# A change to a kernel

A Trainium2 kernel in raw Bass. Each change is traced through the code before it is run; then its result is given, and at the end why.

## The inputs

From the reference program:

~~~python
D_MODEL = 2048
BATCH = 1
SEQ = 256
DEPTH = 2
CHUNK = 64
Q_BLOCK = 128
MLA_HEADS = 8
MLA_Q_RANK = 512
MLA_KV_RANK = 512
MLA_NOPE = 128
MLA_ROPE = 64
MLA_V = 128
ROPE_THETA = 10000.0
GLA_HEADS = 4
GLA_DK = 128
GLA_DV = 256
GLA_GATE_RANK = 16
GLA_GATE_NORM = 16.0
SGU_BLOCK = 128
SGU_DFF = 2 * D_MODEL
SGU_HALF = SGU_DFF // 2
SGU_GROUPS = 16
SGU_GROUP_DIM = SGU_HALF // SGU_GROUPS
N_EXPERTS = 16
N_GROUPS = 4
EXPERTS_PER_GROUP = N_EXPERTS // N_GROUPS
GROUP_SCORE_K = 2
TOP_K = 2
D_EXPERT = 512
ALPHA = (2.0 * DEPTH) ** 0.25
BETA = (8.0 * DEPTH) ** -0.25
EPS = 1e-6
N_EVEN = (DEPTH + 1) // 2
N_ODD = DEPTH // 2
EVEN_WIDTHS = (MLA_Q_RANK, MLA_KV_RANK, MLA_ROPE,
               GLA_HEADS * GLA_DK, GLA_HEADS * GLA_DK, GLA_HEADS * GLA_DV,
               GLA_GATE_RANK, GLA_HEADS * GLA_DV)
EVEN_SPLITS = tuple(int(c) for c in np.cumsum(EVEN_WIDTHS)[:-1])
EVEN_IN = int(sum(EVEN_WIDTHS))
MIX_WIDTH = MLA_HEADS * MLA_V + GLA_HEADS * GLA_DV
~~~

The reference program's inputs, by name, type and shape:

~~~text
x: float32 [1, 256, 2048]
positions: int32 [1, 256]
ev_w_in: float32 [1, 2048, 4176]
ev_q_norm: float32 [1, 512]
ev_kv_norm: float32 [1, 512]
ev_w_uq: float32 [1, 512, 8, 192]
ev_w_ukv: float32 [1, 512, 8, 256]
ev_w_gk2: float32 [1, 16, 512]
ev_b_gk2: float32 [1, 512]
ev_gla_norm: float32 [1, 256]
ev_w_out: float32 [1, 2048, 2048]
od_w_in: float32 [1, 2048, 4096]
od_sgu_ln_g: float32 [1, 2048]
od_sgu_ln_b: float32 [1, 2048]
od_w_s: float32 [1, 16, 128, 128]
od_b_s: float32 [1, 16, 128]
od_w_out: float32 [1, 2048, 2048]
ln_mix_g: float32 [2, 2048]
ln_mix_b: float32 [2, 2048]
ln_ffn_g: float32 [2, 2048]
ln_ffn_b: float32 [2, 2048]
router_w: float32 [2048, 16]
router_b: float32 [16]
moe_w_gate: float32 [2, 16, 2048, 512]
moe_w_up: float32 [2, 16, 2048, 512]
moe_w_down: float32 [2, 16, 512, 2048]
~~~

## The kernel

This version passes the check below. Parts that the changes do not touch are left out, as marked.

~~~python
from contextlib import ExitStack
import numpy as np
import concourse.bass as bass
from concourse import mybir
ALU = mybir.AluOpType
ACT = mybir.ActivationFunctionType
AX_X = mybir.AxisListType.X
F32 = mybir.dt.float32
F32R = mybir.dt.float32r
I32 = mybir.dt.int32
P = 128
D = 2048
SEQ = 256
TT = SEQ // P
KT = D // P
NB = 512
NBLK = D // NB
DEPTH = 2
CHUNK = 64
HEADS, NOPE, ROPE, VD = 8, 128, 64, 128
HALF = ROPE // 2
RANK = 512
GH, GDK, GDV, GRANK = 4, 128, 256, 16
W_IN = 4176
CQ, CKV, KR, GQ, GK, GV, LR, GO = 0, 512, 1024, 1088, 1600, 2112, 3136, 3152
# ... lines 26 to 31 stand in the diff
FAR = 4096.0
C2PI_A, C2PI_B = 6.28125, 0.0019350051879882812
C2PI_C = 2 * np.pi - C2PI_A - C2PI_B
PI_IN = 3.1415925
ROUND = 12582912.0
IN0_FULL = 8
SB_IN0, SB_OUT0 = 0, 9
SB_MOE0 = SB_OUT0 + NBLK
SB_IN1 = SB_MOE0 + 3 * NEXP
SB_OUT1 = SB_IN1 + 8
SB_MOE1 = SB_OUT1 + NBLK
N_ATT_BLOCKS = 2
T_IN0, T_OUT0, T_R0, T_IN1, T_OUT1, T_R1 = range(0, 48, 8)
def land_block(sb):
# ... lines 46 to 53 stand in the diff
def constants():
    c = np.zeros((P, CW), np.float32)
    i = np.arange(P)
    def put(name, value):
        a, b = CONST[name]
        c[:, a:b] = value
    put("ident", np.eye(P))
    put("lower", i[:, None] < i[None, :])
    put("ones", 1.0)
    same = (i[:, None] // CHUNK) == (i[None, :] // CHUNK)
    put("suffix", ((i[:, None] > i[None, :]) & same) / 16.0)
    put("chunk_of", ((i[:, None] // CHUNK) == np.arange(2)[None, :]) / 16.0)
# ... lines 66 to 71 stand in the diff
FILLS = (
    [("gqT", t, "a") for t in range(TT)] + [("lrT", 0, "a")]
    + [("cqT", t, "v") for t in range(TT)] + [("ckvT", t, "v") for t in range(TT)]
    + [("krT", 0, "a")]
# ... lines 76 to 90 left out
    for _k, (_n, _i, _w) in enumerate([f for f in FILLS if f[2] == _who]):
        EMPTIED[(_n, _i)] = (_who, _k + 1)
def build(nc, A, out):
    with ExitStack() as ctx:
        def sem(name):
            return ctx.enter_context(nc.semaphore(name))
        at = [0]
        def sb(name, shape, dt=F32, offset=None):
            size = 4 * int(np.prod(shape[1:]))
            if offset is None:
                offset = at[0]
                at[0] += (size + 31) // 32 * 32
            return nc.alloc_sbuf_tensor_at(name, shape, dt, offset=base + offset)
        base = (nc.sbuf_base + 63) // 64 * 64
        w_land = sb("w_land", [P, 4, 4 * NB])
        split_at = at[0]
        w_hi = sb("w_hi", [P, 4, 4 * NB], F32R)
        w_lo = sb("w_lo", [P, 4, 4 * NB], F32R)
        X = sb("X", [P, TT, D])
        t_at = at[0]
        T_hi = sb("T_hi", [P, KT * SEQ], F32R)
        T_lo = sb("T_lo", [P, KT * SEQ], F32R)
        rows = sb("rows", [P, 2, D])
        const = sb("const", [P, CW])
        rw_hi = sb("rw_hi", [P, KT, NEXP], F32R)
# ... lines 116 to 125 stand in the diff
        x_hi = T_hi[:, :].rearrange("p (a d) -> p a d", a=TT)
        x_lo = T_lo[:, :].rearrange("p (a d) -> p a d", a=TT)
        def cst(name, n=P):
            a, b = CONST[name]
            return const[0:n, a:b]
        ident = cst("ident")
# ... lines 132 to 143 left out
        def over(name, shape, where=o):
            t = sb(name, shape, offset=where[0])
            where[0] += 4 * int(np.prod(shape[1:]))
            return t
# ... lines 148 to 169 left out
        rtmp = over("rtmp", [P, 2, HEADS, HALF], o2)
        assert o2[0] <= t_at + 2 * 4 * KT * SEQ
        o3 = [b_at]
        def moe_buf(name, shape, dt=F32):
            t = sb(name, shape, dt, offset=o3[0])
            o3[0] += (4 * int(np.prod(shape[1:])) + 31) // 32 * 32
# ... lines 176 to 202 stand in the diff
        stats = small[:, 0:TT * 4 * 6].rearrange("p (a n s) -> p a n s", a=TT, n=4)
        meanvar = small[:, 48:52].rearrange("p (a s) -> p a s", a=TT)
        inv_var = small[:, 52:54]
        rstd = small[:, 54:56]
        shift = small[:, 56:58]
        bank = [ctx.enter_context(nc.psum_tensor(f"bank{i}", [P, NB], F32)) for i in range(8)]
        const_in, x_in, rows_in, ws_in = sem("const_in"), sem("x_in"), sem("rows_in"), sem("ws_in")
# ... lines 210 to 225 left out
        logits_done, sigm_done, sel_ready, rank_done, rank_ready, flag_ready, x_scaled = (sem(n) for n in (
            "logits_done", "sigm_done", "sel_ready", "rank_done", "rank_ready", "flag_ready", "x_scaled"))
        sgu_filled, sgu_out, wsT_copied, wsT_ready, v_ready, moe_over = (sem(n) for n in (
            "sgu_filled", "sgu_out", "wsT_copied", "wsT_ready", "v_ready", "moe_over"))
        chain_a, chain_v = sem("chain_a"), sem("chain_v")
        class Stream:
            def __init__(self, tag):
# ... lines 233 to 242 stand in the diff
                self.pt_fill, self.pt_done = s("pt_fill"), s("pt_done")
                self.y_hi_done, self.y_lo_done, self.scat_fill = s("y_hi_done"), s("y_lo_done"), s("scat_fill")
                self.acc0_done, self.acc_done = s("acc0_done"), s("acc_done")
        main = Stream("")
        overflow = [Stream(f"over{layer}_") for layer in range(DEPTH)]
        landed = main.landed
        def ge(eng, s, value):
            if not (isinstance(value, int) and value <= 0):
                eng.wait_ge(s, value)
# ... lines 252 to 270 left out
        def hi(j, n=NB):
            return w_hi[:, j, 0:4 * n].rearrange("p (c n) -> p c n", c=4)
        def lo(j, n=NB):
            return w_lo[:, j, 0:4 * n].rearrange("p (c n) -> p c n", c=4)
# ... lines 275 to 287 left out
        def _(sp):
            sp.dma_start(X[:, 0, :], x_v[:, 0, :]).then_inc(x_in, 16)
            sp.dma_start(X[:, 1, :], x_v[:, 1, :]).then_inc(x_in, 16)
            def load(lb, j, src, s=main, n=NB):
                sp.dma_start(land(j, n), src).then_inc(s.landed[j], 16)
            for j in range(4):
# ... lines 294 to 304 stand in the diff
                [w_ukv[:, :, 0:4, 0:NOPE], w_ukv[:, :, 4:8, 0:NOPE], w_ukv[:, :, 0:4, NOPE:], w_ukv[:, :, 4:8, NOPE:]],
            )
# ... lines 307 to 313 stand in the diff
                        sp.dma_start(w_land[0:GRANK, 0, 0:NB], A["ev_w_gk2"][0]).then_inc(landed[0], 16)
                        sp.dma_start(w_land[GRANK:GRANK + 1, 0, 0:NB], A["ev_b_gk2"]).then_inc(bias_in, 16)
                        continue
                    src = att_units[b][j]
                    heads = src.shape[2]
                    sp.dma_start(w_land[:, j, :].rearrange("p (c h d) -> p c h d", c=4, h=heads), src) \
                        .then_inc(landed[j], 16)
            for b in range(NBLK):
                for j in range(4):
# ... lines 323 to 354 stand in the diff
            for k in range(TT * NBLK):
                a, n = k // NBLK, k % NBLK
                sp.wait_ge(x_ready, 3 * TT * NBLK + k + 1)
                sp.dma_start(out_v[:, a, n * NB:(n + 1) * NB], X[:, a, n * NB:(n + 1) * NB]).then_inc(out_stored, 16)
            sp.wait_ge(out_stored, 16 * TT * NBLK)
        @block.gpsimd
        def _(pool):
            for dst, src in ((const[:], A["const"]), (rw_land[:], A["router_w"].rearrange("(p t) e -> p t e", t=KT)),
# ... lines 363 to 367 left out
                pool.dma_start(dst, src, allow_slow_non_contiguous=True).then_inc(const_in, 16)
            def load_rows(g, b, n):
                if n:
# ... lines 371 to 394 stand in the diff
                        ins = pool.tensor_scalar(X[:, a, :], X[:, a, :], ALPHA, None, ALU.mult)
                    ins.then_inc(x_scaled, 1)
                over_experts(pool, body)
# ... lines 398 to 417 stand in the diff
        def _(pe):
            def three(dst, hi_l, lo_l, hi_r, lo_r, start, stop):
                pe.matmul(dst, hi_l, hi_r, start=start, stop=False)
                pe.matmul(dst, hi_l, lo_r, start=False, stop=False)
                return pe.matmul(dst, lo_l, hi_r, start=False, stop=stop)
            def transposes(t0, src, ready):
                for g in range(8):
# ... lines 425 to 427 left out
                        pe.wait_ge(t_low, t0 + g - 1)
                    for c in range(4):
                        ins = pe.transpose(bank[4 + g % 2][:, c * P:(c + 1) * P], src(a, 4 * q + c), ident)
# ... lines 431 to 437 stand in the diff
                            ins = three(bank[2 * pair + a][:, 0:n], xT_hi[:, t, a * P:(a + 1) * P],
                                        xT_lo[:, t, a * P:(a + 1) * P], hi(j, n)[:, c, :], lo(j, n)[:, c, :],
                                        t == 0, t == KT - 1)
                    ins.then_inc(main.used, 1)
            pe.wait_ge(const_in, 16 * 7)
# ... lines 443 to 570 left out
            for i in range(6):
# ... lines 572 to 576 left out
                for k in range(per):
                    h = h0 + k
                    dst = b[:, k * keys:(k + 1) * keys]
# ... lines 580 to 582 left out
            for i in range(6):
                b = begin("pT", i)
                pe.wait_ge(p_ready, 1 if i < 2 else 2)
                for k in range(4):
                    if i < 2:
                        src = S0[:, 4 * i + k, :]
                    else:
                        m = 4 * (i - 2) + k
                        src = S1[:, m // 2, (m % 2) * P:(m % 2 + 1) * P]
# ... lines 592 to 613 left out
            def route_tokens(layer):
# ... lines 615 to 639 left out
                sel = route[:, 15]
                for a in range(TT):
                    dst = bank[6][:, 64 + 32 * a:64 + 32 * a + NEXP]
                    if a:
                        pe.matmul(dst, cst("ones"), sel[:, 0, :], start=True, stop=False)
                    pe.matmul(dst, cst("lower"), sel[:, a, :], start=a == 0, stop=True)
# ... lines 646 to 662 stand in the diff
                for a in range(TT):
                    pe.matmul(bank[6 + a][:], placeT[:, a * P:(a + 1) * P], y_hi[:, half, :], start=True, stop=False)
# ... lines 665 to 727 stand in the diff
            pe.wait_ge(t_low, T_IN1 + 8)
            gemm_block(SB_IN1, 0)
            gemm_block(SB_IN1 + 1, 1)
            with pe.Fori(1, 4) as i:
# ... lines 732 to 741 left out
            pe.transpose(bank[6][:, 0:GROUPS], bs[:, :], const[0:GROUPS, 0:GROUPS]).then_inc(sgu_filled, 1)
# ... lines 743 to 759 left out
        def _(act):
            chain = Chain(act, chain_a)
            def split(sb, lb, s=main, n=NB, js=range(4)):
                for j in js:
                    act.wait_ge(s.landed[j], 16 * (lb + 1))
                    ge(act, s.used, 4 * (sb - 1) + j + 1)
                    act.copy(w_hi[:, j, 0:4 * n], w_land[:, j, 0:4 * n]).then_inc(s.hi_done, 1)
            def transposed(t0, dst):
                for g in range(8):
                    act.wait_ge(t_filled, t0 + g + 1)
                    act.copy(dst(g), bank[4 + g % 2][:].rearrange("p (c s) -> p c s", c=4)).then_inc(t_high, 1)
# ... lines 771 to 782 left out
            act.wait_ge(const_in, 16 * 7)
            act.copy(rw_hi[:], rw_land[:]).then_inc(rw_high, 1)
# ... lines 785 to 789 left out
            def in0_out(b, half, n=NB):
                act.wait_ge(main.used, 4 * b + 4)
                act.copy(H[:, 0, bass.ds(b * NB, n)], bank[2 * half][:, 0:n]).then_inc(gemm_out_a, 1)
# ... lines 793 to 850 left out
            for a in range(TT):
                v = H[:, a, GO:W_IN]
                act.activation(v, v, ACT.Silu).then_inc(go_silu, 1)
# ... lines 854 to 865 left out
            for i in range(6):
                b = filled("s", i)
                if i < 2:
                    dst = S0[:, 4 * i:4 * i + 4, :]
                else:
                    dst = S1[:, 2 * (i - 2):2 * (i - 2) + 2, :]
# ... lines 872 to 875 left out
            for i in range(6):
                b = filled("pT", i)
                if i < 2:
                    dst = pT0[:, 4 * i:4 * i + 4, :]
                else:
                    dst = pT1[:, 2 * (i - 2):2 * (i - 2) + 2, :, :].rearrange("p h k s -> p (h k) s")
# ... lines 882 to 885 left out
            def experts(s, sb0, e0, lb0):
                split(sb0, lb0, s)
                for q in range(4):
                    tokens_out(s, e0, q)
                def body(e, first, last):
                    E, B, L = e0 + e, sb0 + 3 * e, lb0 + 3 * e
# ... lines 892 to 905 stand in the diff
                    split(B + 2, L + 2, s, js=[3])
                    for n in range(4):
                        act.wait_ge(s.used, 4 * B + 8 + n + 1)
                        ge(act, s.scat_fill, 4 * E + n - 1)
                        act.copy(y_hi[:, n % 2, :], bank[2 + n % 2][:]).then_inc(s.y_hi_done, 1)
                        if not last:
                            split(B + 3, L + 3, s, js=[n])
                over_experts(act, body)
            def tokens_out(s, E, q):
                act.wait_ge(s.xg_fill_h, 4 * E + q + 1)
                act.copy(xg_hi[:, 4 * q:4 * q + 4, :], bank[4][:].rearrange("p (c s) -> p c s", c=4)) \
                    .then_inc(s.xg_out_h, 1)
            def moe(layer):
                layer_norm((0, 3)[layer])
                for k in range(TT * NBLK):
                    a, n = k // NBLK, k % NBLK
                    act.wait_ge(x_ready, 16 * layer + k + 1)
                    act.copy(x_hi[:, a, n * NB:(n + 1) * NB], X[:, a, n * NB:(n + 1) * NB]).then_inc(x_high, 1)
                transposed((T_R0, T_R1)[layer], lambda g: rt_hi[:, g % 2])
                for a in range(TT):
                    act.wait_ge(logits_done, 2 * layer + a + 1)
                    act.activation(route[:, 0, a, :], bank[6 + a][:, 0:NEXP], ACT.Sigmoid).then_inc(sigm_done, 1)
                sb0 = (SB_MOE0, SB_MOE1)[layer]
                experts(main, sb0, layer * NEXP, land_block(sb0))
                act.wait_ge(flag_ready, layer + 1)
                many = act.value_load(flag[0:1, layer:layer + 1])
                with act.If(many > CAP):
                    act.wait_ge(main.used, 4 * (sb0 + 3 * NEXP))
                    act.wait_ge(main.scat_fill, 4 * NEXP * (layer + 1))
# ... lines 935 to 940 left out
            def in1_out(b, half):
                act.wait_ge(main.used, 4 * (SB_IN1 + b) + 4)
# ... lines 943 to 960 left out
            act.copy(bsT[:], bank[6][:, 0:GROUPS]).then_inc(wsT_copied, 1)
            transposed(T_OUT1, xT_group)
            for b in range(1, NBLK):
                split(SB_OUT1 + b, land_block(SB_OUT1 + b))
            moe(1)
        @block.vector
        def _(dve):
# ... lines 968 to 976 stand in the diff
                    dve.tensor_tensor(low(g), bank[4 + g % 2][:].rearrange("p (c s) -> p c s", c=4), high(g),
                                      ALU.subtract).then_inc(t_low, 1)
            def group_of(x):
# ... lines 980 to 982 left out
            def layer_norm(k, x, signal):
# ... lines 984 to 997 left out
                for m in range(TT * NBLK + 1):
                    if m < TT * NBLK:
                        v, g, _ = views[m]
                        dve.wait_ge(ln_scaled, TT * NBLK * k + m + 1)
                        chain(dve.tensor_tensor(v, v, g, ALU.mult))
                    if m:
                        v, _, b = views[m - 1]
                        dve.wait_ge(chain_v, chain.n - (1 if m < TT * NBLK else 0))
                        dve.tensor_tensor(v, v, b, ALU.add).then_inc(signal, 1)
                dve.wait_ge(signal, {0: 8, 1: 16, 2: 8, 3: 24, 4: 32}[k])
                dve.sem_inc(rows_used, 1)
            dve.wait_ge(const_in, 16 * 7)
# ... lines 1010 to 1012 left out
                chain(dve.tensor_scalar(ropet[:, 2, a, :], cst("inv_freq"), posf[:, a:a + 1], None, ALU.mult))
# ... lines 1014 to 1035 left out
            dve.tensor_tensor(rw_lo[:], rw_land[:], rw_hi[:], ALU.subtract).then_inc(rw_split, 1)
            transposed(T_IN0, group_of(xT_hi), group_of(xT_lo))
            split(0)
            def in0_out(b, half, n=NB):
                dve.wait_ge(main.used, 4 * b + 4)
                dve.tensor_copy(H[:, 1, bass.ds(b * NB, n)], bank[2 * half + 1][:, 0:n]).then_inc(gemm_out_v, 1)
# ... lines 1042 to 1068 left out
            dve.tensor_tensor(kr_rot[:, :, HALF:ROPE], ropet[:, 2], ropet[:, 3], ALU.add).then_inc(kr_rotated, 1)
# ... lines 1070 to 1084 left out
            for a in range(TT):
# ... lines 1086 to 1089 left out
                dve.sem_inc(logg_ready, 1)
            for a in range(TT):
# ... lines 1092 to 1103 left out
                dve.tensor_tensor(qrr[:, a, :, HALF:ROPE], rtmp[:, 0], rtmp[:, 1], ALU.add).then_inc(qr_rotated, 1)
# ... lines 1105 to 1166 left out
            def out_projection(sb0, ev0):
                for b in range(NBLK):
                    if b + 1 < NBLK:
                        split(sb0 + b + 1)
                    dve.wait_ge(main.used, 4 * (sb0 + b) + 4)
# ... lines 1172 to 1181 left out
            def route_tokens(layer):
                r = [route[:, i] for i in range(16)]
                score, biased, ing, e1, oh1, masked, sel = r[0], r[1], r[2], r[3], r[4], r[5], r[15]
# ... lines 1185 to 1187 left out
                def step(ins):
                    chain(ins)
                    chain.wait()
# ... lines 1191 to 1223 left out
                chain(dve.tensor_tensor(sel, oh1, r[10], ALU.add))
                chain.wait()
                dve.sem_inc(sel_ready, 1)
                tt(r[12], score, sel, ALU.mult)
                step(dve.tensor_reduce(one[3], r[12], AX_X, ALU.add))
                step(dve.reciprocal(one[4], one[3]))
# ... lines 1230 to 1239 stand in the diff
                    .then_inc(s.xg_out_l, 1)
            def experts(s, sb0, e0):
                split(sb0, s)
                for q in range(4):
                    tokens_out(s, e0, q)
                def add(E, n):
                    m = 4 * E + n
                    dve.wait_ge(s.scat_fill, m + 1)
# ... lines 1248 to 1271 stand in the diff
                        tokens_out(s, E + 1, 3)
                    split(B + 2, s, js=[3])
                    dve.wait_ge(s.cur_v, E + 1)
                    for n in range(4):
                        dve.wait_ge(s.y_hi_done, 4 * E + n + 1)
                        dve.tensor_tensor(y_lo[:, n % 2, :], bank[2 + n % 2][:], y_hi[:, n % 2, :], ALU.subtract) \
                            .then_inc(s.y_lo_done, 1)
                        if n:
                            add(E, n - 1)
                        if not last:
                            split(B + 3, s, js=[n])
                    add(E, 3)
                over_experts(dve, body)
            def moe(layer):
                layer_norm((0, 3)[layer], X, x_ready)
                for k in range(TT * NBLK):
# ... lines 1288 to 1290 left out
                    dve.tensor_tensor(x_lo[:, a, v], X[:, a, v], x_hi[:, a, v], ALU.subtract).then_inc(x_low, 1)
# ... lines 1292 to 1295 left out
                dve.wait_ge(flag_ready, layer + 1)
                many = dve.value_load(flag[0:1, layer:layer + 1])
                with dve.If(many > CAP):
                    dve.wait_ge(main.acc_done, 4 * NEXP * (layer + 1))
                    experts(overflow[layer], 0, 0)
                    dve.wait_ge(overflow[layer].acc_done, 4 * NEXP)
                    dve.wait_ge(overflow[layer].acc0_done, 4 * NEXP)
                dve.wait_ge(main.acc_done, 4 * NEXP * (layer + 1))
                dve.wait_ge(main.acc0_done, 4 * NEXP * (layer + 1))
                dve.sem_inc(moe_over, 1)
# ... lines 1306 to 1351 left out
~~~

## The check

Each version is built for the chip and then run in the instruction-level simulator with its race detector on. The run must end, and the outputs must be finite and agree with the reference within bounds. A version can fail by a data race, a semaphore race, a deadlock, NaN or inf, wrong values, a read of memory that it has not written, or a refusal by the build. The simulator fills memory that was never written with NaN and refuses most reads of bytes that still belong to an earlier tile.

## Change 1, to the kernel above

~~~diff
--- before.py
+++ after.py
@@ -26,6 +26,8 @@
 GROUPS = 16
 NEXP, NGRP, EPG, DEXP = 16, 4, 4, 512
 CAP = 128
+PACK = CAP // 2
+POOL_SLOT = 3
 ALPHA = (2.0 * DEPTH) ** 0.25
 EPS = 1e-6
 BIG = 3.0e38
@@ -46,8 +48,8 @@
     return sb + (N_ATT_BLOCKS if sb >= SB_OUT0 else 0)
 CONST = {}
 _at = 0
-for _n, _w in [("ident", P), ("lower", P), ("ones", P), ("suffix", P), ("chunk_of", 2), ("iota0", P), ("iota1", P),
-               ("inv_freq", HALF), ("four", NGRP), ("sixteen", NEXP)]:
+for _n, _w in [("ident", P), ("lower", P), ("ones", P), ("suffix", P), ("chunk_of", 2), ("iota0", P), ("iota1", P), ("pair", P),
+               ("inv_freq", HALF), ("four", NGRP), ("sixteen", NEXP), ("powers", NEXP)]:
     CONST[_n] = (_at, _at + _w)
     _at += _w
 CW = _at
@@ -66,6 +68,8 @@
     put("iota0", i[None, :])
     put("iota1", CAP + i[None, :])
     put("inv_freq", (np.float32(1) / (10000.0 ** (np.arange(0, ROPE, 2) / ROPE)).astype(np.float32))[None, :])
+    put("pair", (i[:, None] % PACK) == (i[None, :] % PACK))
+    put("powers", (2.0 ** np.arange(NEXP))[None, :])
     put("four", (NGRP - np.arange(NGRP))[None, :])
     put("sixteen", (NEXP - np.arange(NEXP))[None, :])
     return c
@@ -116,10 +120,12 @@
         rw_lo = sb("rw_lo", [P, KT, NEXP], F32R)
         rbias = sb("rbias", [P, NEXP])
         gains = sb("gains", [P, 2, 4])
+        gn_at = at[0]
         gnorm = sb("gnorm", [P, GDV])
         small = sb("small", [P, 160])
         flag = sb("flag", [P, DEPTH], I32)
-        flagf = sb("flagf", [P, DEPTH])
+        pack_bits = sb("pack_bits", [P, DEPTH], I32)
+        flagf = sb("flagf", [P, 2, DEPTH])
         b_at = at[0]
         xT_hi = T_hi[:, :].rearrange("p (t s) -> p t s", t=KT)
         xT_lo = T_lo[:, :].rearrange("p (t s) -> p t s", t=KT)
@@ -176,27 +182,30 @@
             return t
         xg_hi = moe_buf("xg_hi", [P, KT, CAP], F32R)
         xg_lo = moe_buf("xg_lo", [P, KT, CAP], F32R)
-        hT_hi = moe_buf("hT_hi", [P, 4, CAP], F32R)
-        hT_lo = moe_buf("hT_lo", [P, 4, CAP], F32R)
-        hid = moe_buf("hid", [P, DEXP])
-        gsil = moe_buf("gsil", [P, DEXP])
+        hT = moe_buf("hT", [P, 4, 2 * CAP], F32R)
+        hT_hi, hT_lo, hT_pack = hT[:, :, 0:CAP], hT[:, :, CAP:2 * CAP], hT[:, :, PACK:PACK + CAP]
+        gate_sb = moe_buf("gate_sb", [P, DEXP])
+        up_sb = moe_buf("up_sb", [P, DEXP])
+        gsil, hid = gate_sb, up_sb
+        y_at = o3[0]
         y_hi = moe_buf("y_hi", [P, 2, NB], F32R)
         y_lo = moe_buf("y_lo", [P, 2, NB], F32R)
         place_r = moe_buf("place_r", [P, TT, CAP], F32R)
         place = moe_buf("place", [P, TT, CAP])
         placeT = moe_buf("placeT", [P, SEQ], F32R)
-        route = moe_buf("route", [P, 16, TT, NEXP])
-        rank = moe_buf("rank", [P, TT, NEXP])
+        route = sb("route", [P, 16, TT, NEXP], offset=y_at)
+        rank = moe_buf("rank", [P, 2, TT, NEXP])
+        packed = moe_buf("packed", [P, NEXP])
         comb = moe_buf("comb", [P, TT, NEXP])
-        cur = moe_buf("cur", [P, 3, TT])
+        cur = moe_buf("cur", [P, 5, TT])
         rt_hi = sb("rt_hi", [P, 2, 4, P], F32R, offset=b_at)
         rt_lo = sb("rt_lo", [P, 2, 4, P], F32R, offset=b_at + 4096)
         o4 = [b_at]
         UV = over("UV", [P, TT, 2 * D], o4)
         U, V = UV[:, :, 0:D], UV[:, :, D:2 * D]
         ws = over("ws", [P, GROUPS, P], o4)
-        bs = over("bs", [GROUPS, P], o4)
-        bsT = over("bsT", [P, GROUPS], o4)
+        bs = sb("bs", [GROUPS, P], offset=gn_at)
+        bsT = sb("bsT", [P, GROUPS], offset=gn_at + 512)
         wsT = sb("wsT", [P, GROUPS, P], offset=t_at)
         end = max(st_at + 400, o3[0], o4[0])
         assert base + end <= nc.sbuf_usable_end, (base + end, nc.sbuf_usable_end)
@@ -233,10 +242,12 @@
                 def s(name):
                     return sem(tag + name)
                 self.landed = [s(f"landed{j}") for j in range(4)]
-                self.hi_done, self.lo_done, self.used = s("hi_done"), s("lo_done"), s("used")
+                self.hi_done, self.used = s("hi_done"), s("used")
+                self.lo_done = [s(f"lo_done{j}") for j in range(4)]
                 self.xg_fill_h, self.xg_fill_l = s("xg_fill_h"), s("xg_fill_l")
                 self.xg_out_h, self.xg_out_l = s("xg_out_h"), s("xg_out_l")
-                self.silu_done, self.h_done, self.hT_fill = s("silu_done"), s("h_done"), s("hT_fill")
+                self.g_out, self.u_out, self.gT_fill = s("g_out"), s("u_out"), s("gT_fill")
+                self.silu_done, self.h_done = s("silu_done"), s("h_done")
                 self.hT_hi_done, self.hT_lo_done = s("hT_hi_done"), s("hT_lo_done")
                 self.cur_ready, self.cur_seen, self.cur_v = s("cur_ready"), s("cur_seen"), s("cur_v")
                 self.place_ready, self.place_r_ready = s("place_ready"), s("place_r_ready")
@@ -294,11 +305,11 @@
                 load(0, j, w_in0[:, 4 * j:4 * j + 4, 0:NB])
             with sp.Fori(1, IN0_FULL) as b:
                 for j in range(4):
-                    sp.wait_ge(main.lo_done, 4 * (b - 1) + j + 1)
+                    sp.wait_ge(main.lo_done[j], b)
                     load(b, j, w_in0[:, 4 * j:4 * j + 4, bass.ds(b * NB, NB)])
             tail = W_IN - IN0_FULL * NB
             for j in range(4):
-                sp.wait_ge(main.lo_done, 4 * (IN0_FULL - 1) + j + 1)
+                sp.wait_ge(main.lo_done[j], IN0_FULL)
                 load(IN0_FULL, j, w_in0[:, 4 * j:4 * j + 4, IN0_FULL * NB:W_IN], n=tail)
             att_units = (
                 [None, w_uq[:, :, :, NOPE:NOPE + ROPE], w_uq[:, :, 0:4, 0:NOPE], w_uq[:, :, 4:8, 0:NOPE]],
@@ -307,7 +318,7 @@
             for b in range(2):
                 for j in range(4):
                     if b == 0:
-                        sp.wait_ge(main.lo_done, 4 * IN0_FULL + j + 1)
+                        sp.wait_ge(main.lo_done[j], IN0_FULL + 1)
                     else:
                         sp.wait_ge(att_filled, FILL_AT[(("z", 1), ("qr", 1), ("qn", 1), ("qn", 3))[j]] + 1)
                     if b == 0 and j == 0:
@@ -323,32 +334,34 @@
                     if b == 0:
                         sp.wait_ge(att_filled, FILL_AT[(("kn", 1), ("kn", 3), ("v", 1), ("v", 3))[j]] + 1)
                     else:
-                        sp.wait_ge(main.lo_done, 4 * (SB_OUT0 + b - 1) + j + 1)
+                        sp.wait_ge(main.lo_done[j], SB_OUT0 + b)
                     load(0, j, w_out0[j // 2, :, 4 * (j % 2):4 * (j % 2) + 4, b * NB:(b + 1) * NB])
             def experts(layer, s, sb0):
                 def body(e, first, last):
                     for part in range(3):
                         for j in range(4):
                             if not (first and part == 0 and sb0 == 0):
-                                sp.wait_ge(s.lo_done, 4 * (sb0 + 3 * e + part - 1) + j + 1)
+                                sp.wait_ge(s.lo_done[j], sb0 + 3 * e + part)
                             load(0, j, moe_src(layer, e, part, j), s)
                 over_experts(sp, body)
             def overflow_pass(layer):
                 sp.wait_ge(flag_ready, layer + 1)
                 many = sp.value_load(flag[0:1, layer:layer + 1])
                 with sp.If(many > CAP):
-                    sp.wait_ge(main.lo_done, 4 * ((SB_MOE0, SB_MOE1)[layer] + 3 * NEXP))
+                    for j in range(4):
+                        sp.wait_ge(main.lo_done[j], (SB_MOE0, SB_MOE1)[layer] + 3 * NEXP)
                     experts(layer, overflow[layer], 0)
-                    sp.wait_ge(overflow[layer].lo_done, 4 * 3 * NEXP)
+                    for j in range(4):
+                        sp.wait_ge(overflow[layer].lo_done[j], 3 * NEXP)
             experts(0, main, SB_MOE0)
             overflow_pass(0)
             with sp.Fori(0, 8) as b:
                 for j in range(4):
-                    sp.wait_ge(main.lo_done, 4 * (SB_IN1 + b - 1) + j + 1)
+                    sp.wait_ge(main.lo_done[j], SB_IN1 + b)
                     load(0, j, w_in1[:, 4 * j:4 * j + 4, bass.ds(b * NB, NB)])
             for b in range(NBLK):
                 for j in range(4):
-                    sp.wait_ge(main.lo_done, 4 * (SB_OUT1 + b - 1) + j + 1)
+                    sp.wait_ge(main.lo_done[j], SB_OUT1 + b)
                     load(0, j, w_out1[:, 4 * j:4 * j + 4, b * NB:(b + 1) * NB])
             experts(1, main, SB_MOE1)
             overflow_pass(1)
@@ -371,24 +384,39 @@
                     pool.wait_ge(rows_used, n)
                 pool.dma_start(rows[:, 0, :], g.partition_broadcast(P)).then_inc(rows_in, 16)
                 pool.dma_start(rows[:, 1, :], b.partition_broadcast(P)).then_inc(rows_in, 16)
-            def experts(layer, s, e0, iota):
+            def split(sb, s=main, n=NB):
+                j = POOL_SLOT
+                pool.wait_ge(s.hi_done, 4 * sb + j + 1)
+                pool.tensor_tensor(w_lo[:, j, 0:4 * n], w_land[:, j, 0:4 * n], w_hi[:, j, 0:4 * n], ALU.subtract) \
+                    .then_inc(s.lo_done[j], 1)
+            def experts(layer, s, sb0, e0, iota):
                 def one_hot(e, dst, ready, col, count):
-                    pool.tensor_copy(cur[:, col, :], rank[:, :, bass.ds(e, 1)].rearrange("p a o -> p (a o)")) \
+                    kinds = 2 if s is main and dst is place else 1
+                    pool.tensor_copy(cur[:, col:col + kinds, :].rearrange("p k a -> p (k a)"),
+                                     rank[:, 0:kinds, :, bass.ds(e, 1)].rearrange("p k a o -> p (k a o)")) \
                         .then_inc(s.cur_ready, 1)
                     pool.wait_ge(s.cur_ready, count)
                     pool.sem_inc(s.cur_seen, 1)
-                    for a in range(TT):
-                        ins = pool.tensor_scalar(dst[:, a, :], cst(iota), cur[:, col, a:a + 1], None, ALU.is_equal)
+                    for k in range(kinds):
+                        cols = slice(k * PACK, CAP if k == kinds - 1 else PACK)
+                        for a in range(TT):
+                            ins = pool.tensor_scalar(dst[:, a, cols], cst(iota)[:, cols],
+                                                     cur[:, col + k, a:a + 1], None, ALU.is_equal)
                     ins.then_inc(ready, 1)
                 def body(e, first, last):
-                    E = e0 + e
+                    E, B = e0 + e, sb0 + 3 * e
                     ge(pool, s.pt_fill, E)
                     one_hot(e, place, s.place_ready, 0, 2 * E + 2)
+                    split(B + 1, s)
+                    split(B + 2, s)
                     if last:
                         return
+                    pool.wait_ge(s.xg_fill_h, 4 * (E + 1))
                     pool.wait_ge(s.xg_fill_l, 4 * (E + 1))
-                    one_hot(e + 1, place_r, s.place_r_ready, 1, 2 * E + 3)
-                one_hot(0, place_r, s.place_r_ready, 1, 2 * e0 + 1)
+                    one_hot(e + 1, place_r, s.place_r_ready, 2, 2 * E + 3)
+                    split(B + 3, s)
+                one_hot(0, place_r, s.place_r_ready, 2, 2 * e0 + 1)
+                split(sb0, s)
                 if s is main:
                     pool.wait_ge(t_filled, (T_R0, T_R1)[layer] + 8)
                     for a in range(TT):
@@ -398,20 +426,30 @@
             def moe(layer):
                 pool.wait_ge(rank_ready, layer + 1)
                 pool.wait_ge(flag_ready, layer + 1)
-                experts(layer, main, layer * NEXP, "iota0")
+                experts(layer, main, (SB_MOE0, SB_MOE1)[layer], layer * NEXP, "iota0")
                 many = pool.value_load(flag[0:1, layer:layer + 1])
                 with pool.If(many > CAP):
                     pool.wait_ge(main.scat_fill, 4 * NEXP * (layer + 1))
-                    experts(layer, overflow[layer], 0, "iota1")
+                    experts(layer, overflow[layer], 0, 0, "iota1")
             load_rows(A["ln_mix_g"][0:1], A["ln_mix_b"][0:1], 0)
+            pool.wait_ge(const_in, 16 * 7)
+            with pool.Fori(0, IN0_FULL) as b:
+                split(b)
+            split(IN0_FULL, n=W_IN - IN0_FULL * NB)
+            for b in range(NBLK):
+                split(SB_OUT0 + b)
             load_rows(A["ln_ffn_g"][0:1], A["ln_ffn_b"][0:1], 1)
-            pool.wait_ge(const_in, 16 * 7)
             moe(0)
             load_rows(A["od_sgu_ln_g"], A["od_sgu_ln_b"], 2)
             pool.wait_ge(moe_over, 1)
             pool.dma_start(ws[:], A["od_w_s"][0].rearrange("g i j -> i g j")).then_inc(ws_in, 16)
             pool.dma_start(bs[:], A["od_b_s"][0]).then_inc(ws_in, 16)
+            with pool.Fori(0, 8) as b:
+                split(SB_IN1 + b)
+            split(SB_OUT1)
             load_rows(A["ln_mix_g"][1:2], A["ln_mix_b"][1:2], 3)
+            for b in range(1, NBLK):
+                split(SB_OUT1 + b)
             load_rows(A["ln_ffn_g"][1:2], A["ln_ffn_b"][1:2], 4)
             moe(1)
         @block.tensor
@@ -431,7 +469,7 @@
                     ins.then_inc(t_filled, 1)
             def gemm_block(sb, pair, n=NB):
                 for j in range(4):
-                    pe.wait_ge(main.lo_done, 4 * sb + j + 1)
+                    pe.wait_ge(main.lo_done[j], sb + 1)
                     for a in range(TT):
                         for c in range(4):
                             t = 4 * j + c
@@ -646,17 +684,25 @@
                 for a in range(TT):
                     ins = pe.matmul(bank[6][:, 128:128 + NEXP], cst("ones"), sel[:, a, :], start=a == 0, stop=a == 1)
                 ins.then_inc(rank_done, 1)
-            def gather(s, E, groups):
-                for g in groups:
-                    part, q = g % 2, g // 2
-                    src = (x_hi, x_lo)[part]
-                    ge(pe, (s.xg_out_h, s.xg_out_l)[part], 4 * E + q)
-                    for c in range(4):
-                        t = 4 * q + c
-                        for a in range(TT):
-                            ins = pe.matmul(bank[4 + part][:, c * P:(c + 1) * P], src[:, a, t:D:KT], place_r[:, a, :],
-                                            start=a == 0, stop=a == TT - 1)
-                    ins.then_inc((s.xg_fill_h, s.xg_fill_l)[part], 1)
+            def gather(s, E, qs, pack):
+                for q in qs:
+                    ge(pe, s.xg_out_h, 4 * E + q)
+                    ge(pe, s.xg_out_l, 4 * E + q)
+                    for part, src in enumerate((x_hi, x_lo)):
+                        for c in range(4):
+                            t = 4 * q + c
+                            if pack:
+                                dst = bank[4][:, c * P + part * PACK:c * P + (part + 1) * PACK]
+                            else:
+                                dst = bank[4 + part][:, c * P:(c + 1) * P]
+                            for a in range(TT):
+                                ins = pe.matmul(dst, src[:, a, t:D:KT], place_r[:, a, 0:PACK if pack else CAP],
+                                                start=a == 0, stop=a == TT - 1)
+                            if part and c == 2 and pack:
+                                ins.then_inc(s.xg_fill_l, 1)
+                        if part == 0 and not pack:
+                            ins.then_inc(s.xg_fill_h, 1)
+                    ins.then_inc(s.xg_fill_h if pack else s.xg_fill_l, 1)
             def scatter(s, m, half):
                 pe.wait_ge(s.y_lo_done, m + 1)
                 ge(pe, s.acc_done, m)
@@ -665,63 +711,90 @@
                     ins = pe.matmul(bank[6 + a][:], placeT[:, a * P:(a + 1) * P], y_lo[:, half, :],
                                     start=False, stop=True)
                 ins.then_inc(s.scat_fill, 1)
-            def experts(layer, s, sb0, e0):
+            def experts(layer, s, sb0, e0, bits):
+                def either(e, step):
+                    if bits is None:
+                        step(False)
+                        return
+                    with pe.If(((bits >> e) & 1) == 1):
+                        step(True)
+                    with pe.Else():
+                        step(False)
                 pe.wait_ge(s.place_r_ready, e0 + 1)
-                gather(s, e0, range(8))
+                either(0, lambda pack: gather(s, e0, range(4), pack))
                 def body(e, first, last):
                     E, B = e0 + e, sb0 + 3 * e
-                    for part in range(2):
-                        if part == 0:
-                            pe.wait_ge(s.xg_out_h, 4 * (E + 1))
-                            pe.wait_ge(s.xg_out_l, 4 * (E + 1))
-                            ge(pe, s.h_done, E)
-                        for j in range(4):
-                            pe.wait_ge(s.lo_done, 4 * (B + part) + j + 1)
-                            for c in range(4):
-                                t = 4 * j + c
-                                ins = three(bank[part][:], xg_hi[:, t, :], xg_lo[:, t, :], hi(j)[:, c, :],
-                                            lo(j)[:, c, :], t == 0, t == KT - 1)
-                            ins.then_inc(s.used, 1)
-                            if part == 0 and j == 0 and not first:
-                                scatter(s, 4 * E - 1, 1)
+                    pe.wait_ge(s.xg_out_h, 4 * (E + 1))
+                    pe.wait_ge(s.xg_out_l, 4 * (E + 1))
+                    ge(pe, s.h_done, E)
+                    def gate_up(pack):
+                        for part in range(2):
+                            for j in range(4):
+                                pe.wait_ge(s.lo_done[j], B + part + 1)
+                                for c in range(4):
+                                    t = 4 * j + c
+                                    if pack:
+                                        pe.matmul(bank[part][:], xg_hi[:, t, :], hi(j)[:, c, :],
+                                                  start=t == 0, stop=False)
+                                        ins = pe.matmul(bank[part][:], xg_hi[:, t, :], lo(j)[:, c, :],
+                                                        start=False, stop=t == KT - 1)
+                                    else:
+                                        ins = three(bank[part][:], xg_hi[:, t, :], xg_lo[:, t, :], hi(j)[:, c, :],
+                                                    lo(j)[:, c, :], t == 0, t == KT - 1)
+                                ins.then_inc(s.used, 1)
+                                if part == 0 and j == 0 and not first:
+                                    scatter(s, 4 * E - 1, 1)
+                    either(e, gate_up)
                     pe.wait_ge(s.place_ready, E + 1)
                     for a in range(TT):
                         ins = pe.transpose(bank[2][:, a * P:(a + 1) * P], place[:, a, :], ident)
                     ins.then_inc(s.pt_fill, 1)
                     if not last:
                         pe.wait_ge(s.place_r_ready, E + 2)
-                        gather(s, E + 1, range(4))
-                    pe.wait_ge(s.h_done, E + 1)
-                    for c in range(4):
-                        ins = pe.transpose(bank[3][:, c * P:(c + 1) * P], hid[:, c:DEXP:4], ident)
-                    ins.then_inc(s.hT_fill, 1)
+                        either(e + 1, lambda pack: gather(s, E + 1, range(0, 2), pack))
+                    def turn(pack):
+                        for part, (src, out_sem) in enumerate(((gate_sb, s.g_out), (up_sb, s.u_out))):
+                            pe.wait_ge(out_sem, E + 1)
+                            for c in range(4):
+                                ins = pe.matmul(bank[part][:, c * P:(c + 1) * P], src[:, c:DEXP:4],
+                                                cst("pair") if pack else ident, start=True, stop=True)
+                            ins.then_inc(s.gT_fill, 1)
+                    either(e, turn)
                     if not last:
-                        gather(s, E + 1, range(4, 8))
-                    for n in range(4):
-                        pe.wait_ge(s.lo_done, 4 * (B + 2) + n + 1)
-                        if n == 0:
-                            pe.wait_ge(s.hT_lo_done, E + 1)
-                            pe.wait_ge(s.pt_done, E + 1)
-                        if n >= 2:
-                            pe.wait_ge(s.y_lo_done, 4 * E + n - 1)
-                        for c in range(4):
-                            ins = three(bank[2 + n % 2][:], hT_hi[:, c, :], hT_lo[:, c, :], hi(n)[:, c, :],
-                                        lo(n)[:, c, :], c == 0, c == 3)
-                        ins.then_inc(s.used, 1)
-                        if n:
-                            scatter(s, 4 * E + n - 1, (n - 1) % 2)
+                        either(e + 1, lambda pack: gather(s, E + 1, range(2, 4), pack))
+                    def down(pack):
+                        for n in range(4):
+                            pe.wait_ge(s.lo_done[n], B + 3)
+                            if n == 0:
+                                pe.wait_ge(s.hT_lo_done, E + 1)
+                                pe.wait_ge(s.pt_done, E + 1)
+                            if n >= 2:
+                                pe.wait_ge(s.y_lo_done, 4 * E + n - 1)
+                            for c in range(4):
+                                y = bank[2 + n % 2][:]
+                                if pack:
+                                    pe.matmul(y, hT_pack[:, c, :], hi(n)[:, c, :], start=c == 0, stop=False)
+                                    ins = pe.matmul(y, hT_pack[:, c, :], lo(n)[:, c, :], start=False, stop=c == 3)
+                                else:
+                                    ins = three(y, hT_hi[:, c, :], hT_lo[:, c, :], hi(n)[:, c, :],
+                                                lo(n)[:, c, :], c == 0, c == 3)
+                            ins.then_inc(s.used, 1)
+                            if n:
+                                scatter(s, 4 * E + n - 1, (n - 1) % 2)
+                    either(e, down)
                     if last:
                         scatter(s, 4 * E + 3, 1)
                 over_experts(pe, body)
             def moe(layer):
                 route_tokens(layer)
                 pe.wait_ge(x_low, 8 * (layer + 1))
-                experts(layer, main, (SB_MOE0, SB_MOE1)[layer], layer * NEXP)
                 pe.wait_ge(flag_ready, layer + 1)
+                bits = pe.value_load(pack_bits[0:1, layer:layer + 1])
+                experts(layer, main, (SB_MOE0, SB_MOE1)[layer], layer * NEXP, bits)
                 many = pe.value_load(flag[0:1, layer:layer + 1])
                 with pe.If(many > CAP):
                     pe.wait_ge(main.acc_done, 4 * NEXP * (layer + 1))
-                    experts(layer, overflow[layer], 0, 0)
+                    experts(layer, overflow[layer], 0, 0, None)
             moe(0)
             transposes(T_IN1, lambda a, t: X[:, a, t:D:KT],
                        lambda a, q: pe.wait_ge(x_ready, 8 + 4 * (a + 1)))
@@ -892,14 +965,16 @@
                     split(B + 1, L + 1, s)
                     split(B + 2, L + 2, s, js=range(3))
                     act.wait_ge(s.used, 4 * B + 8)
-                    act.activation(gsil[:], bank[0][:], ACT.Silu).then_inc(s.silu_done, 1)
+                    act.copy(gate_sb[:], bank[0][:]).then_inc(s.g_out, 1)
                     act.wait_ge(s.pt_fill, E + 1)
                     act.copy(placeT[:], bank[2][:, 0:SEQ]).then_inc(s.pt_done, 1)
                     if not last:
                         tokens_out(s, E + 1, 0)
                         tokens_out(s, E + 1, 1)
-                    act.wait_ge(s.hT_fill, E + 1)
-                    act.copy(hT_hi[:], bank[3][:].rearrange("p (c s) -> p c s", c=4)).then_inc(s.hT_hi_done, 1)
+                    act.wait_ge(s.gT_fill, 2 * E + 1)
+                    act.activation(gsil[:], bank[0][:], ACT.Silu).then_inc(s.silu_done, 1)
+                    act.wait_ge(s.h_done, E + 1)
+                    act.copy(hT_hi, hid[:].rearrange("p (c s) -> p c s", c=4)).then_inc(s.hT_hi_done, 1)
                     if not last:
                         tokens_out(s, E + 1, 2)
                         tokens_out(s, E + 1, 3)
@@ -968,9 +1043,11 @@
             chain = Chain(dve, chain_v)
             def split(sb, s=main, n=NB, js=range(4)):
                 for j in js:
+                    if j == POOL_SLOT:
+                        continue
                     dve.wait_ge(s.hi_done, 4 * sb + j + 1)
                     dve.tensor_tensor(w_lo[:, j, 0:4 * n], w_land[:, j, 0:4 * n], w_hi[:, j, 0:4 * n], ALU.subtract) \
-                        .then_inc(s.lo_done, 1)
+                        .then_inc(s.lo_done[j], 1)
             def transposed(t0, high, low):
                 for g in range(8):
                     dve.wait_ge(t_high, t0 + g + 1)
@@ -1230,10 +1307,19 @@
                 tt(comb[:], r[12], one[4].to_broadcast([P, TT, NEXP]), ALU.mult)
                 step(dve.tensor_scalar(r[13], sel, -FAR, FAR, ALU.mult, ALU.add))
                 dve.wait_ge(rank_done, layer + 1)
-                step(dve.tensor_reduce(flagf[:, layer:layer + 1], bank[6][:, 128:128 + NEXP], AX_X, ALU.max))
-                dve.tensor_copy(flag[:, layer:layer + 1], flagf[:, layer:layer + 1]).then_inc(flag_ready, 1)
+                counts = bank[6][:, 128:128 + NEXP]
+                step(dve.tensor_scalar(packed[:], counts, float(PACK), None, ALU.is_le))
+                step(dve.tensor_tensor(e1[:, 0, :], packed[:], cst("powers"), ALU.mult))
+                chain(dve.tensor_reduce(flagf[:, 0, layer:layer + 1], counts, AX_X, ALU.max))
+                step(dve.tensor_reduce(flagf[:, 1, layer:layer + 1], e1[:, 0, :], AX_X, ALU.add))
+                chain(dve.tensor_copy(flag[:, layer:layer + 1], flagf[:, 0, layer:layer + 1]))
+                step(dve.tensor_copy(pack_bits[:, layer:layer + 1], flagf[:, 1, layer:layer + 1]))
                 got = bank[6][:, 64:128].rearrange("p (a e) -> p a e", a=TT)[:, :, 0:NEXP]
-                dve.tensor_tensor(rank[:], got, r[13], ALU.add).then_inc(rank_ready, 1)
+                step(dve.tensor_tensor(rank[:, 0], got, r[13], ALU.add))
+                step(dve.scalar_tensor_tensor(rank[:, 1], packed[:].unsqueeze(1).to_broadcast([P, TT, NEXP]),
+                                              float(PACK), rank[:, 0], ALU.mult, ALU.add))
+                dve.sem_inc(flag_ready, 1)
+                dve.sem_inc(rank_ready, 1)
             def tokens_out(s, E, q):
                 dve.wait_ge(s.xg_fill_l, 4 * E + q + 1)
                 dve.tensor_copy(xg_lo[:, 4 * q:4 * q + 4, :], bank[5][:].rearrange("p (c s) -> p c s", c=4)) \
@@ -1248,24 +1334,27 @@
                     ge(dve, s.acc_done, m - 3)
                     for a in range(TT):
                         v = X[:, a, n * NB:(n + 1) * NB]
-                        ins = dve.scalar_tensor_tensor(v, bank[6 + a][:], cur[:, 2, a:a + 1], v, ALU.mult, ALU.add)
+                        ins = dve.scalar_tensor_tensor(v, bank[6 + a][:], cur[:, 4, a:a + 1], v, ALU.mult, ALU.add)
                         if a == 0:
                             ins.then_inc(s.acc0_done, 1)
                     ins.then_inc(s.acc_done, 1)
                 def body(e, first, last):
                     E, B = e0 + e, sb0 + 3 * e
                     ge(dve, s.acc_done, 4 * E)
-                    dve.tensor_copy(cur[:, 2, :], comb[:, :, bass.ds(e, 1)].rearrange("p a o -> p (a o)")) \
+                    dve.tensor_copy(cur[:, 4, :], comb[:, :, bass.ds(e, 1)].rearrange("p a o -> p (a o)")) \
                         .then_inc(s.cur_v, 1)
                     split(B + 1, s)
                     split(B + 2, s, js=range(3))
-                    dve.wait_ge(s.silu_done, E + 1)
-                    dve.tensor_tensor(hid[:], gsil[:], bank[1][:], ALU.mult).then_inc(s.h_done, 1)
+                    dve.wait_ge(s.used, 4 * B + 8)
+                    dve.tensor_copy(up_sb[:], bank[1][:]).then_inc(s.u_out, 1)
                     if not last:
                         tokens_out(s, E + 1, 0)
                         tokens_out(s, E + 1, 1)
+                    dve.wait_ge(s.silu_done, E + 1)
+                    dve.wait_ge(s.gT_fill, 2 * E + 2)
+                    dve.tensor_tensor(hid[:], gsil[:], bank[1][:], ALU.mult).then_inc(s.h_done, 1)
                     dve.wait_ge(s.hT_hi_done, E + 1)
-                    dve.tensor_tensor(hT_lo[:], bank[3][:].rearrange("p (c s) -> p c s", c=4), hT_hi[:],
+                    dve.tensor_tensor(hT_lo, hid[:].rearrange("p (c s) -> p c s", c=4), hT_hi,
                                       ALU.subtract).then_inc(s.hT_lo_done, 1)
                     if not last:
                         tokens_out(s, E + 1, 2)
~~~

### Trace

1. Hunks in order.
- Constants: PACK=64, POOL_SLOT=3, and the constant columns "pair" and "powers".
- SBUF: pack_bits is added and flagf widened. hT merges hT_hi and hT_lo. gate_sb/up_sb alias gsil/hid. route moves onto y_at, rank doubles, packed is added, cur has 5 columns, and bs/bsT move onto gnorm.
- Semaphores: lo_done becomes four; g_out, u_out and gT_fill are new; hT_fill goes.
- SP: every lo_done wait is rewritten per slot.
- Pool: it gains split for slot 3 and two-kind one_hot, and its splits are placed through the program.
- PE: gather, gate_up, turn and down take a pack branch over banks 0 to 5.
- ACT: copies the gate, applies Silu after the turn, fills hT_hi from hid.
- DVE: skips slot 3, copies up, forms the pack bits and two ranks.

2. SP counts. Old `4 * (b - 1) + j + 1` on one counter becomes `wait_ge(main.lo_done[j], b)`. Block b-1 is the b-th increment of slot j, so b=1 needs 1 and b=7 needs 7. The tail needs 8 and the attention loads need 9, after in0 blocks 0..8. For experts, sb0+3e+part with sb0=13 gives 13 for the first load, after 9+4 blocks. The counts agree.

3. Space. y_at = b_at + 8192 + 8192 + 4096 + 2048 + 2048 = b_at+24576, and route is 2048 bytes inside y_hi. Does route still live when y_hi is written? ACT writes y_hi only after `s.used` 4B+9. PE reaches that after its flag_ready wait, which DVE raises after the last read of r[13], closed by `step(...)`. For bs over gnorm: Pool issues that DMA after `wait_ge(moe_over, 1)`, past layer 0's mixer. No overlap in use appears.

4. Packed arithmetic. Gather writes bank 4 at c*128+part*64, so bank 4 is full: hi in columns 0..63, lo in 64..127 of each c. Each two-matmul group ends before the next start clears the bank's bits, as the Trainium skill's PSUM page requires. The "pair" matmul sums rows i and i+64 and duplicates the result. hT[64:192] is then hi of the tokens followed by lo. place uses rank in columns 0..63 and rank+64 in 64..127, so scatter adds both halves. The values hold.

5. Bank 5 in pack mode: DVE still copies it in tokens_out. The bank holds old transposes and is not unwritten; xg_lo is not read for a packed expert. In pack mode xg_fill_l rises at c==2 and xg_fill_h at the end. Pool waits for both before rewriting place_r. That hazard is closed.

6. Banks 0 and 1. PE rewrites bank 0 after g_out E+1 and bank 1 after u_out E+1. ACT overwrites gate_sb after gT_fill 2E+1, and DVE overwrites up_sb after 2E+2. The next expert waits `ge(pe, s.h_done, E)`, which follows silu_done. These are ordered.

7. Slot 3 on Pool: `pool.wait_ge(s.hi_done, 4 * sb + j + 1)`, then the subtract into w_lo. Both operands are in SBUF, so Pool may touch them. ACT rewrites w_hi slot 3 only after used, which follows lo_done[3]. Buffer reuse is fine between GEMM blocks. For SB_OUT0, anything laid over w_lo by the attention stands in lines left out, so it stays undecided.

8. Does Pool's program order fit ACT's? Run expert 0 of layer 0: E=0, B=13, not last. Before the loop, Pool does `one_hot(0, place_r, ...)` giving place_r_ready=1, then split(13), which needs hi_done 56. ACT's `split(sb0, lb0, s)` brings hi_done to 56, so that passes.

9. Pool body: one_hot(place) gives place_ready 1. split(14) needs hi_done 4*14+4=60. split(15) needs 4*15+4=64. Only after that come the xg_fill waits and `one_hot(e + 1, place_r, ...)`, which raises place_r_ready to 2.

10. ACT body: `split(B + 1, ...)` takes hi_done to 60, and `split(B + 2, L + 2, s, js=range(3))` takes it to 63. Then come the used wait, the gate copy and placeT, then `tokens_out(s, E + 1, 0)`, which waits xg_fill_h >= 4*1+0+1=5. The 64th increment comes from `split(B + 2, L + 2, s, js=[3])`, which stands after tokens_out(E+1, 2) and (E+1, 3).

11. PE: gather for expert 0 gives xg_fill_h 4. gate_up runs, its slot-3 waits being lo_done[3] 14 and 15. Pool's split(13) and split(14) supply those. The place transposes follow. Then `pe.wait_ge(s.place_r_ready, E + 2)` needs 2 before `gather(s, E + 1, range(0, 2), pack)` can raise xg_fill_h to 5.

12. Is there a way out of that ring? Pool stands at hi_done >= 64 with 63 present. ACT stands at xg_fill_h >= 5 with 4 present. PE stands at place_r_ready >= 2 with 1 present. Each increment sits later in the stream of the engine that is blocked. DVE cannot help: it now skips j == 3 and never increments hi_done or place_r_ready. The pack choice does not matter, since both branches of gather come after the same wait. The only other hi_done increments are ACT's own. In the old Pool body nothing waited on hi_done before one_hot(e+1), so this ring is new.

13. Remaining places. load_rows(…, 1) after the SB_OUT0 splits suits the order of the first layer norm. load_rows 3 waits for the sgu norm, whose rows were loaded earlier. pack_bits reaches at most 65535, exact in fp32, and is read after flag_ready. Whether the builder takes `bits >> e` on a loop register and a nested If/Else, the Trainium skill does not say; nothing printed speaks against it.

14. Weighing. The three-way wait among Pool, ACT and PE occurs at the first expert of layer 0 on every schedule. The possible overlay race in the attention rests only on unseen lines. The forecast is that the run stops in the first expert and never ends.

Verdict before the run: it deadlocks (chance of passing: 3 in 100).

### Result

The version deadlocked.

~~~text
DeadlockException: Deadlock detected!
simulate(): machine quiescent with 15 timeline(s) still parked — deadlock:
  Core 0: PE waits for PL, PL waits for ACT, ACT waits for PE.
  The program has branches, so an instruction said to be still to come may never run.
  Core 0: PE is stuck at I-3128 (RegisterAlu, just after kernel.py:750): place_r_ready (Sem182)
~~~

## Trying a fix

Step 12 found this ring. The message's PE waits on `place_r_ready` (needs 2, has 1), PL on `hi_done` 64, ACT on `xg_fill_h` 5. Pool's `split(B + 2, s)` must follow `one_hot(e + 1, ...)`, matching ACT, whose late slot 3 copy stays put.

~~~diff
--- before.py
+++ after.py
@@ -409,10 +409,11 @@
                     one_hot(e, place, s.place_ready, 0, 2 * E + 2)
                     split(B + 1, s)
-                    split(B + 2, s)
                     if last:
+                        split(B + 2, s)
                         return
                     pool.wait_ge(s.xg_fill_h, 4 * (E + 1))
                     pool.wait_ge(s.xg_fill_l, 4 * (E + 1))
                     one_hot(e + 1, place_r, s.place_r_ready, 2, 2 * E + 3)
+                    split(B + 2, s)
                     split(B + 3, s)
                 one_hot(0, place_r, s.place_r_ready, 2, 2 * e0 + 1)
~~~

`place_r_ready` 2 now precedes Pool's wait for `hi_done` 64, so PE can gather, ACT can pass its four `tokens_out` calls and make the slot 3 copy. The last expert still splits B+2, and each expert still adds three to `lo_done[3]`. No buffer moves. What remains is what the deadlock hid: the packed branches and Pool's later splits in layer 1. Chance of passing: 80 in 100.

The patched version passed the check.

The pass confirms that the ring is gone from the order of the code; the patched version was not run on a chip. It cures the fault and gives up no printed overlap, since ACT copies slot 3 of that block late anyway. The cause credits the message with too much: it gives `place_r_ready`, but no 2 or 1, and names neither `hi_done` nor `xg_fill_h`; those come from the code. Counted by Pool's bodies, the last expert adds only two to `lo_done[3]`; `split(sb0, s)` before the loop supplies the other one, so the total is three per expert. Whether the run took the overflow branch, which shares the body, is not shown.

## Why change 1 failed

The rule comes from the code: a wait holds back everything later in its engine's stream, so a wait may not stand ahead of the increment that its own supplier is waiting for through others. Before the change DVE split slot 3 with `split(B + 2, s, js=[3])`, after its `tokens_out` calls, as ACT did. A chip would hang too, since the Trainium skill's page on debugging hangs lists unsatisfiable semaphore waits as a cause (not run).

The trace in hindsight. The forecast was right. Steps 8 to 12 decided it and hold; step 12 sets out the ring.

Step 7 left the attention overlay of `w_lo` open, and step 13's remark on when the sgu rows are loaded and used rests partly on lines left out. The check reported no race there in the patched version, which leaves those lines as they were. Step 13 also left open whether `bits >> e` and the If/Else would build. The failing version reached the simulator, so it was built, and the patched version passed the check with these lines unchanged.

To carry over. When part of a job moves to another engine's in-order stream, place each new wait there against the increments that stand behind it, and follow one iteration round all the engines, including the one that supplies the last slot late.
